# A change to a kernel

A Trainium2 kernel in raw Bass. Each change is traced through the code before it is run; then its result is given, and at the end why.

## The inputs

From the reference program:

~~~python
D_MODEL = 2048
BATCH = 1
SEQ = 256
DEPTH = 2
EPS = 1e-6
POOL_WINDOWS = (2, 4, 8, 16)
POOL_GROUPS = len(POOL_WINDOWS)
POOL_WIDTH = D_MODEL // 2
POOL_GC = POOL_WIDTH // POOL_GROUPS
DSA_HEADS = 16
DSA_HEAD_DIM = 64
DSA_WIDTH = DSA_HEADS * DSA_HEAD_DIM
IDX_HEADS = 16
IDX_DIM = 64
DSA_MAX_TOPK = 256
Q_BLOCK = 128
SWA_Q_HEADS = 32
SWA_KV_HEADS = 4
SWA_HEAD_DIM = 64
SWA_WIDTH = SWA_Q_HEADS * SWA_HEAD_DIM
WINDOW = 128
NUM_BUCKETS = 32
MAX_DISTANCE = 1024
BIAS_HEADS = 32
EVEN_SPLITS = (POOL_WIDTH, POOL_WIDTH,
               DSA_WIDTH, DSA_HEAD_DIM, DSA_HEAD_DIM,
               DSA_WIDTH,
               IDX_HEADS * IDX_DIM, IDX_DIM, IDX_HEADS)
EVEN_IN = sum(EVEN_SPLITS)
EVEN_OUT_IN = POOL_WIDTH + DSA_WIDTH
ODD_SPLITS = (SWA_WIDTH, SWA_KV_HEADS * SWA_HEAD_DIM, SWA_KV_HEADS * SWA_HEAD_DIM, SWA_WIDTH)
ODD_IN = sum(ODD_SPLITS)
DEPTH_2 = 1
N_HEADS = 8
HEAD_DIM = 128
ATTN_W = N_HEADS * HEAD_DIM
MOBA_BLOCK = 256
MOBA_TOPK = 3
LRU_CONV = 4
def setup_inputs(seed=0):
    out = dict(first_inputs(seed))
    for name, value in second_inputs(seed + 1).items():
        if name != "x":
            out[name + "_2"] = value
    return out
def setup_inputs(seed=0):
    import zlib
    import numpy as np
    out = dict(_drawn_inputs(seed))
    spreads = {}
    factors = {'even_norm': 2.721,
     'even_pool_scale': 5.976,
     'even_q_gain': 8.0,
     'even_k_gain': 8.0,
     'odd_norm': 8.0,
     'odd_q_gain': 8.0,
     'odd_k_gain': 8.0,
     'odd_sinks': 8.775,
     'norm_mix_g_2': 12.13,
     'gate_b_2': 30.915,
     'rel_table_2': 200.0,
     'lru_ba_2': 200.0,
     'lru_bx_2': 200.0,
     'norm_mlp_g_2': 110.139,
     'final_g_2': 21.78,
     'lru_conv_b_2': 64.0,
     'lru_lambda_2': 26.472,
     'w_attn_o_2': 7.786,
     'lru_conv_w_2': 8.0,
     'lru_wa_2': 8.0,
     'lru_wx_2': 8.0,
     'w_lru_o_2': 8.0}
    for name, (base, spread) in spreads.items():
        noise = np.random.default_rng([zlib.crc32(name.encode()), seed]).standard_normal(out[name].shape)
        drawn = base * np.exp(spread * noise) if base else spread * noise
        out[name] = jnp.asarray(drawn.astype(out[name].dtype))
    for name, factor in factors.items():
        out[name] = (out[name] * factor).astype(out[name].dtype)
    return out
~~~

## The kernel

This version passes the check below. Parts that the changes do not touch are left out, as marked.

~~~python
import math
from contextlib import ExitStack, contextmanager
import numpy as np
import concourse.bass as bass
from concourse import mybir
F32 = mybir.dt.float32
F32R = mybir.dt.float32r
ALU = mybir.AluOpType
ACT = mybir.ActivationFunctionType
AX_X = mybir.AxisListType.X
P = 128
T = 256
D = 2048
NT = D // P
HALF = NT // 2
UNIT = HALF * T
EPS = 1e-6
# ... lines 18 to 23 stand in the diff
MHD = 128
TOPK = 64
TAKEN = -3.0e38
FUTURE = -1.0e38
ROWS = 384
# ... lines 29 to 47 left out
WIDE = 512
ROUNDS = D // WIDE
LAST_SUBS = 4
# ... lines 51 to 59 left out
class Count:
    def __init__(self, sem):
        self.sem, self.base, self.i, self.step = sem, 0, None, 0
    @property
    def value(self):
        return self.base if self.i is None else self.i * self.step + self.base
    def add(self, n=1):
        self.base += n
        return self.value
@contextmanager
def loop(eng, n, steps):
    starts = [c.base for c, _ in steps]
    with eng.Fori(0, n) as i:
        for c, step in steps:
            c.i, c.step = i, step
        yield i
    for (c, step), start in zip(steps, starts):
        assert c.base == start + step, (c.sem, c.base - start, step)
        c.base, c.i = start + n * step, None
class Attention:
# ... lines 80 to 93 left out
    def n_flushes(self, u):
        return sum(last for *_, last in self.units[:u])
# ... lines 96 to 111 left out
BEFORE = {}
# ... lines 113 to 117 left out
def build(nc, x_in, w_in, small_in_dram, tables_in, onehot_in, const_in, final_in, gate_in, out):
    n_subs = w_in.shape[0]
    bias_rows = nc.dram_tensor("bias_rows", [DSA_HEADS + SWA_HEADS + MOBA_HEADS, ROWS], F32, kind="Internal")
    place = [-(-nc.sbuf_base // 64) * 64]
    def fixed(name, shape, dt=F32):
        t = nc.alloc_sbuf_tensor_at(name, shape, dt, offset=place[0])
        place[0] += -(-4 * int(np.prod(shape[1:])) // 32) * 32
        assert place[0] <= nc.sbuf_usable_end, (name, place[0])
        return t
    def view(name, shape, offset, dt=F32):
        return nc.alloc_sbuf_tensor_at(name, shape, dt, offset=offset)
    with ExitStack() as ctx:
# ... lines 130 to 138 stand in the diff
        g_at = place[0]
        G2 = fixed("G2", [P, NT, 2, T], F32R)
        GH, GL = G2[:, :, 0, :], G2[:, :, 1, :]
        s_at = place[0]
        S = fixed("S", [P, 8 * HALF, T])
        small = fixed("small", [P, N_SMALL])
        ident = fixed("ident", [P, P])
        ones = fixed("ones", [P, P])
        pair = fixed("pair", [P, 2])
        rs = fixed("rs", [P, T])
        rs_tok = fixed("rs_tok", [P, 2])
        SQACC = fixed("SQACC", [P, 2, T])
        LO = fixed("LO", [P, 2, T])
        pts_at = place[0]
        pts = fixed("pts", [P, 2, 512])
        TF = fixed("TF", [P, 512])
        o_sb = fixed("o_sb", [P, 512])
        rq_at = place[0]
        rq = fixed("rq", [P, 64])
        neg_max = fixed("neg_max", [P, 4, 4])
        sums = fixed("sums", [P, 2, 8])
        r_sums = fixed("r_sums", [P, 8])
        sink_d = fixed("sink_d", [P, 4, 4])
        sink_e = fixed("sink_e", [P, 2, 8])
        q_var = fixed("q_var", [P, 2, 16])
        gg = fixed("gg", [P, 2])
# ... lines 165 to 171 left out
        TABS = view("TABS", [33, 96], unit(7) + 4 * 3 * ROWS)
        SQTMP = view("SQTMP", [P, 2, T], pts_at)
        ONEHOT = view("ONEHOT", [33, 3, ROWS], unit(6))
        ROWS_SB = view("ROWS_SB", [32, 3, ROWS], unit(7))
        EA, EB, KT1, IKT = S[:, 40, :], S[:, 41, :], S[:, 42, :], S[:, 43, :]
        V1 = view("V1", [P, 2, P], unit(5) + 16 * T)
        IW = view("IW", [P, 2, P], unit(5) + 20 * T)
        SCORE = view("SCORE", [P, 384], unit(5) + 24 * T)
        TOP8 = view("TOP8", [P, 2, 8], unit(5) + 30 * T)
        INV = view("INV", [P, 4, 16], unit(5) + 30 * T + 64)
        RELU = view("RELU", [P, 2, 512], gunit(0))
        SQ1 = view("SQ1", [P, HALF, T], gunit(1))
        KSQ1 = view("KSQ1", [P, T], gunit(0) + 16 * T)
        RK1 = view("RK1", [P, T], gunit(0) + 20 * T)
        WINDOW = [view(f"WINDOW{k}", [P, HALF, T], gunit(k)) for k in range(2)]
        K2 = view("K2", [P, 4, T], unit(4))
        V2 = view("V2", [P, 2, 2, P], unit(4) + 16 * T)
        KV2 = view("KV2", [P, 4, T], unit(5))
        KSQ2 = view("KSQ2", [P, 2, T], unit(5) + 16 * T)
        RK2 = view("RK2", [P, 2, T], unit(5) + 24 * T)
        SQ2 = view("SQ2", [P, 4, T], unit(7))
        V3 = view("V3", [P, 2, HALF, P], gunit(3))
        SC2 = view("SC2", [P, HALF, 2, T], unit(5), F32R)
        SCH, SCL = SC2[:, :, 0, :], SC2[:, :, 1, :]
        XC2 = view("XC2", [P, HALF, 2, T], gunit(2), F32R)
        XCH, XCL = XC2[:, :, 0, :], XC2[:, :, 1, :]
        LRU_I = view("LRU_I", [P, HALF, T], gunit(2))
        LRU_A = view("LRU_A", [P, HALF, T], gunit(3))
        LRU_A2 = view("LRU_A2", [P, HALF, T], pts_at)
        LRU_M = S[:, 24:32, :]
        XC = S[:, 56:64, :]
        SP8 = view("SP8", [P, 8, HALF], rq_at)
        MIX = view("MIX", [P, 2, D], s_at)
        SG = view("SG", [P, 2, WIDE], s_at + 4 * 16 * T)
        YT = view("YT", [P, 2, WIDE], s_at + 4 * 20 * T)
        GATE_B = [view(f"GATE_B{k}", [P, D], s_at + 4 * t * T) for k, t in enumerate((24, 56, 32))]
        UT = S[:, 0:2, :]
        UU = S[:, 4:6, :]
        XT = view("XT", [P, 2, D], s_at + 4 * 32 * T)
        GAIN = view("GAIN", [P, D], s_at + 4 * 48 * T)
        Y = view("Y", [P, 2, D], s_at + 4 * 16 * T)
        SQ_OUT = view("SQ_OUT", [P, 2 * ROUNDS, WIDE], h_at)
        PART = view("PART", [P, 2, ROUNDS], s_at + 4 * 12 * T)
        LAST_RS = view("LAST_RS", [P, 2, 4], s_at + 4 * 13 * T)
        LBUF = {a: view(f"L{n}", [P, 2, 4, T], o) for n, (a, o) in
                enumerate(((DSA, unit(7)), (SWA, unit(5)), (MOBA, gunit(2))))}
        BBUF = {a: view(f"B{n}", [P, 2, 4, T], o) for n, (a, o) in
                enumerate(((DSA, unit(6)), (SWA, unit(6)), (MOBA, unit(7))))}
        GP = ctx.enter_context(nc.psum_tensor("GP", [P, 2, 4, T], F32))
        LOG = ctx.enter_context(nc.psum_tensor("LOG", [P, 2, 512], F32))
        PT = ctx.enter_context(nc.psum_tensor("PT", [P, 4, P], F32))
        OP = ctx.enter_context(nc.psum_tensor("OP", [P, 512], F32))
        def gate_sums(gate, n):
            if gate == 0:
                return LOG[:, n // 2, (n % 2) * T:(n % 2 + 1) * T]
# ... lines 227 to 233 stand in the diff
        consts_in = sem("consts_in")
        first_left = sem("first_left")
        gain_in, small_in, sq0_ready = sem("gain_in"), sem("small_in"), sem("sq0_ready")
        x_in_sem = [sem(f"x_in{k}") for k in range(4)]
        hh_ready, hl_ready = sem("hh_ready"), sem("hl_ready")
        gh_ready, gl_ready = sem("gh_ready"), sem("gl_ready")
        sq_ready, ssq_done = sem("sq_ready"), sem("ssq_done")
        var_ready, std_ready = sem("var_ready"), sem("std_ready")
        gate_ready = sem("gate_ready")
        dve_step, pool_step, act_step = sem("dve_step"), sem("pool_step"), sem("act_step")
        consts_set = sem("consts_set")
        rows_done, rows_copied, rows_stored = sem("rows_done"), sem("rows_copied"), sem("rows_stored")
        bias_in = [sem("bias_in0"), sem("bias_in1")]
        idx_ready, idx_free, relu_used = sem("idx_ready"), sem("idx_free"), sem("relu_used")
        score_ready, score_causal = sem("score_ready"), sem("score_causal")
        log_ready, log_free = sem("log_ready"), sem("log_free")
        max_ready, p_ready = sem("max_ready"), sem("p_ready")
        pt_ready, pt_taken, pv_done = sem("pt_ready"), sem("pt_taken"), sem("pv_done")
        o_ready, ot_ready, ot_taken, gated = sem("o_ready"), sem("ot_ready"), sem("ot_taken"), sem("gated")
        out_ready, out_done, last_squares = sem("out_ready"), sem("out_done"), sem("last_squares")
        xt_ready, xt_taken, gain_last, last_rs = sem("xt_ready"), sem("xt_taken"), sem("gain_last"), sem("last_rs")
        half_done, half_added, third_ready = sem("half_done"), sem("half_added"), sem("third_ready")
        mix_ready, mix_turned = sem("mix_ready"), sem("mix_turned")
        gate_b_in = [sem(f"gate_b_in{k}") for k in range(3)]
        q2_squared, q2_summed, q2_taken = sem("q2_squared"), sem("q2_summed"), sem("q2_taken")
        silu1, silu2, kv_head_ready = sem("silu1"), sem("silu2"), sem("kv_head_ready")
        once = {n: sem(n) for n in (
# ... lines 261 to 264 left out
            "sp_ready", "lru_taken", "decays", "a_squared", "m2_ready", "mult_ready", "gelu_ready",
            "lru_ready")}
        block = ctx.enter_context(nc.Block())
        @block.sync
        def _(sp):
# ... lines 270 to 279 stand in the diff
                sp.wait_ge(third_ready, h + 1)
                sp.wait_ge(out_ready, 2 * h + 2)
                sp.dma_start(out[:, h, 2 * WIDE:], Y[:, h, 2 * WIDE:]).then_inc(out_done, 16)
            sp.wait_ge(out_done, 16 * 4)
        @block.tensor
        def _(pe):
            sub, blk = Count(subs_used), Count(psum_free)
            pt_free = [None]
            def three(o, wh, wl, r2, start, stop):
                pe.matmul(o, wh, r2[:, 0, :], start=start, stop=False, skip_group_check=True)
                high = pe.matmul(o, wh, r2[:, 1, :], start=False, stop=False, skip_group_check=True)
                return high, pe.matmul(o, wl, r2[:, 0, :], start=False, stop=stop, skip_group_check=True)
            def by_halves(o, w, r, start, stop):
                for m in range(2):
                    c = slice(HD * m, HD * m + HD)
                    mm = pe.matmul(o[c], w[:, c], r, start=start, stop=stop, skip_group_check=True)
# ... lines 296 to 302 stand in the diff
                elif blk.base >= 2:
                    pe.wait_ge(psum_free, blk.value - 1)
                blk.add()
                return blk.base - 1
            def gemm(R2, nkt=NT, k0=0, ready=None, tiles=None, tick=None, after={}):
                ps = halves_of(open_block())
                for group in [(j,) for j in range(nkt // 4)] if ready or tiles is not None else [range(nkt // 4)]:
                    for i, j in enumerate(group):
                        if ready is not None:
                            done, before, step = ready
                            pe.wait_ge(done, before + step * (j + 1))
                        pe.wait_ge(hi_ready, sub.value + i + 1)
                        wh = WH[:, (sub.base + i) % AHEAD].rearrange("p (k n) -> p k n", k=4)
                        for k in range(4):
                            if tiles is not None:
                                pe.wait_ge(hl_ready, tiles + 4 * j + k + 1)
                            for n in range(2):
                                mm = pe.matmul(ps[:, n], wh[:, k, n * P:(n + 1) * P], R2[:, k0 + 4 * j + k],
                                               start=(j == 0 and k == 0), stop=False, skip_group_check=True)
                        mm.then_inc(highs_used, 1)
# ... lines 323 to 329 stand in the diff
                                               R2[:, k0 + 4 * j + k, 0, :], start=False,
                                               stop=(4 * j + k == nkt - 1), skip_group_check=True)
                        mm.then_inc(subs_used, 1)
                        sub.add()
                        if j in after:
# ... lines 335 to 337 left out
            def by_token(R2=G2, n=8, k0=0, first=None, tiles=None, after={}, last=False):
                ps = GP[:, open_block() % 2].rearrange("p (h n) t -> p h (n t)", h=2)
                def held(part, h, w, j, k, start=False, stop=False):
                    return pe.matmul(ps[:, h], R2[:, k0 + 2 * j + k, part, h * P:(h + 1) * P], w[:, k],
                                     start=start, stop=stop, skip_group_check=True)
                def highs(slot, j, h, k):
                    w = WH[:, slot].rearrange("p (k n) -> p k n", k=2)
                    held(0, h, w, j, k, start=(j == 0 and k == 0))
                    return held(1, h, w, j, k)
                def lows(slot, j, h):
                    w = WL[:, slot].rearrange("p (k n) -> p k n", k=2)
                    for k in range(2):
                        mm = held(0, h, w, j, k, stop=(j == n - 1 and k == 1))
                    return mm
                for j in range(n - LAST_SUBS if last else n):
                    if first is not None:
                        pe.wait_ge(gl_ready, first + j)
                    pe.wait_ge(hi_ready, sub.value + 1)
                    for k in range(2):
                        if tiles is not None:
                            pe.wait_ge(hl_ready, tiles + 2 * j + k + 1)
# ... lines 359 to 367 stand in the diff
                        after[j]()
# ... lines 369 to 379 stand in the diff
                            mm.then_inc(half_done, 1)
            def gemm_pair(R2, tiles, waits, tick):
                halves, n = [], 0
                for b, pairs in ((0, range(6)), (1, range(6)), (0, (6, 7)), (1, (6, 7))):
                    if pairs[0] == 0:
                        halves.append(GP[:, open_block() % 2])
# ... lines 386 to 394 stand in the diff
                                c = slice(m * P, (m + 1) * P)
                                high, mm = three(halves[b][:, m], wh[:, k, c], wl[:, k, c], R2[:, kt],
                                                 start=(j == 0 and k == 0 and m % 2 == 0), stop=(j == 7 and k == 1))
                        high.then_inc(highs_used, 1)
                        mm.then_inc(subs_used, 1)
                        sub.add()
                        tick(n)
                        n += 1
            def gemms(n, R2):
                with loop(pe, n, [(sub, 4 * AHEAD), (blk, 4)]):
                    for _ in range(4):
# ... lines 406 to 411 left out
            def transposes(src, wait, done, free):
# ... lines 413 to 415 left out
                for b, ap in enumerate(src):
                    mm = pe.transpose(PT[:, b, :], ap, ident[:, :])
                mm.then_inc(done, 1)
                pt_free[0] = free
            def attend(a, tick, q_of, k_of, v_of):
                u0, bank0, pk0, f0 = BEFORE[a]
                L = LBUF[a]
                for u, d, flush in reversed(a.due(tick)):
                    chunk, qt, _ = a.units[u]
                    nk, packs = P * (qt + 1), a.packs(u)
                    bank, pk, fl = bank0 + a.n_banks(u), pk0 + a.n_packs(u), f0 + a.n_flushes(u)
                    if d == 0:
# ... lines 428 to 430 left out
                        for m, b in turns if a.hd == HD else sorted(turns, key=lambda t: t[1]):
                            h = a.banks(u)[b][m]
                            mm = pe.matmul(LOG[:, (bank + b) % 2, m * nk:(m + 1) * nk],
                                           q_of(4 * chunk + h, qt), k_of(4 * chunk + h, nk),
                                           start=True, stop=True, skip_group_check=True)
                            if m == 1:
                                mm.then_inc(log_ready, 1)
# ... lines 438 to 441 left out
                    if d - 6 in range(len(packs)):
# ... lines 443 to 446 left out
                        for b, (h, kt) in enumerate(packs[k]):
                            c = (4 * (chunk % a.per) + h) * a.hd
                            mm = by_halves(OP[:, c:c + a.hd], pts[:, (pk + k) % 2, b * P:(b + 1) * P],
                                           v_of(4 * chunk + h, kt), start=(c == 0 and kt == 0), stop=(kt == qt))
                        mm.then_inc(pv_done, 1)
# ... lines 452 to 454 left out
            def bias_tables():
                pe.wait_ge(consts_in, 16 * 4)
                pe.wait_ge(psum_free, 1)
                for k, o in enumerate((LOG[0:32, 0, 0:ROWS], LOG[32:64, 1, 0:ROWS], OP[64:96, 0:ROWS])):
                    mm = pe.matmul(o, TABS[0:33, 32 * k:32 * k + 32], ONEHOT[0:33, k, :], start=True, stop=True)
                mm.then_inc(rows_done, 1)
# ... lines 461 to 466 left out
            def index(n):
# ... lines 468 to 473 left out
                for m, h0 in enumerate(even):
                    for b in range(2):
                        h, r = h0 + b, slice(HD * b, HD * b + HD)
                        mm = pe.matmul(LOG[:, b, m * nk:(m + 1) * nk],
                                       S[r, h // 2, qt * P:(qt + 1) * P], IKT[r, 0:nk],
                                       start=True, stop=True, skip_group_check=True)
                        if m == len(even) - 1:
                            mm.then_inc(idx_ready, 1)
            def tick1(n):
# ... lines 483 to 496 left out
                if n == L1_QUERIES + 2:
                    pe.wait_ge(once["q1_squared"], 1)
                    pe.wait_ge(idx_free, 12)
                    for qt in range(2):
                        for t in range(HALF):
                            c = DSA_HEADS * qt + 2 * t
                            mm = by_halves(LOG[:, 1, c:c + 2], SQ1[:, t, qt * P:(qt + 1) * P], pair[:, :],
                                           start=True, stop=True)
                    mm.then_inc(once["q1_summed"], 1)
                if n == DSA.at[0]:
                    pe.wait_ge(once["dsa_operands"], 1)
                attend(DSA, n, half_rows(lambda h: HALF + h // 2),
                       lambda h, nk: KT1[HD * (h % 2):HD * (h % 2) + HD, 0:nk],
                       lambda h, kt: V1[:, kt, HD:2 * HD])
            for b in range(20):
                gemm(H2, tick=lambda j: tick1(4 * b + j))
# ... lines 513 to 521 stand in the diff
                            c = slice(n * P, (n + 1) * P)
                            kt = 4 * half + 2 * g + k
                            high, mm = three(ps[:, 2 * g + n], wh[:, g, k, c], wl[:, g, k, c], G2[:, kt],
                                       start=(k == 0 and n == 0), stop=(k == 1))
                high.then_inc(highs_used, 1)
                mm.then_inc(subs_used, 1)
                sub.add()
                tick1(L1_POOL + half)
            gemm_pair(G2, L1_OUT_TILES, (2, 4, 5, 6), lambda n: tick1(L1_POOL + 2 + n))
            gemms(1, G2)
            gemm(H2, tiles=16)
            ssq(1)
            gemm(H2)
            def tick2(n):
# ... lines 536 to 538 left out
                if n == 4:
                    pe.wait_ge(once["ksq2"], 1)
                    pe.wait_ge(log_free, BEFORE[SWA][1])
                    for a in range(2):
                        r = slice(HD * a, HD * a + HD)
                        mm = pe.matmul(LOG[r, 0, :].rearrange("p (a t) -> p a t", a=2), ones[r, 0:HD],
                                       KSQ2[r, :, :], start=True, stop=True, skip_group_check=True)
                    mm.then_inc(once["ksq2_summed"], 1)
# ... lines 547 to 551 left out
                if n in L2_SUMS:
# ... lines 553 to 555 left out
                    for qt in range(2):
                        for t in range(4):
                            c = 8 * qt + 2 * t
                            mm = by_halves(PT[:, 0, c:c + 2], SQ2[:, t, qt * P:(qt + 1) * P], pair[:, :],
                                           start=True, stop=True)
                    mm.then_inc(q2_summed, 1)
                    pt_free[0] = (q2_taken, j + 1)
            for b in range(16):
                gemm(H2, tick=lambda j: tick2(4 * b + j))
            gemm_pair(G2, range(NT), (8, 10, 12, 14), lambda n: tick2(64 + n))
            gemms(1, G2)
            by_token(H2, tiles=32, after={3: lambda: ssq(2)})
            by_token(H2)
            gemms(2, H2)
# ... lines 570 to 573 left out
                       lambda h, nk: S[:, HALF + h, 0:nk], lambda h, kt: V3[:, kt, h, :])
            def lru_gates(half):
                if half == 0:
                    pe.wait_ge(once["xc_lo"], 1)
                    pe.wait_ge(log_free, BEFORE[MOBA][1] + MOBA.n_banks(4))
# ... lines 579 to 589 stand in the diff
                sub.add()
            for b in range(20):
                gemm(H2, tick=lambda j: tick3(4 * b + j))
# ... lines 593 to 602 stand in the diff
            for q in range(ROUNDS):
                by_token(H2, after={3 + 2 * h: lambda h=h: turn_mix(q - 1, h) for h in range(2)} if q else {})
                pe.wait_ge(once["sc_lo1"], 1)
                by_token(SC2, 4)
            gemm(G2, ready=(gl_ready, 19, 2), after={h: lambda h=h: turn_mix(3, h) for h in range(2)})
# ... lines 608 to 610 left out
            gemm(H2, tiles=48)
# ... lines 612 to 616 left out
            for n in range(1, 8):
                gemm(H2)
                turn(n)
            for g in range(4):
                if g:
                    gemms(2, H2)
                by_token(first=28 + 8 * g)
                by_token()
                by_token()
                by_token(last=(g == 3))
# ... lines 627 to 642 stand in the diff
            def block_splits(tick=None, subs=4):
                if tick:
                    splits(2)
                    tick(0)
                    splits(2)
# ... lines 648 to 652 left out
            def leave_low(subs):
                act.wait_ge(subs_used, used.add(subs))
                if blk.base:
                    act.wait_ge(psum_free, blk.value)
                blk.add()
                act.activation(LO[:, :, :], halves_of(blk.base - 1)[:, :, 1, :], ACT.Copy).then_inc(lo_taken, 1)
            def wide_splits(n, tick=None):
                splits(n, tick)
                used.add(n)
                blk.add()
# ... lines 663 to 667 left out
            def h_hi(gain, t0, n, ready):
                act.wait_ge(*ready)
                for k in range(n):
                    act.activation(HH[:, bass.ds(t0 + k, 1), :], X[:, bass.ds(t0 + k, 1), :], ACT.Copy,
                                   scale=small[:, bass.ds(t0 + (SMALL[gain] + k), 1)]).then_inc(hh_ready, 1)
            def paired_residual_blocks(gain, tick):
                wide_splits(14, tick)
                first = (psum_free, blk.value)
# ... lines 676 to 678 left out
                used.add(2)
                blk.add()
                second = (psum_free, blk.value)
# ... lines 682 to 684 left out
                used.add(4)
                blk.add()
                h_hi(gain, 8, 2, (psum_free, blk.value))
                for t0 in (10, 12, 14):
                    wide_splits(4)
                    h_hi(gain, t0, 2, (psum_free, blk.value))
            def mix_hi(q, h):
                act.wait_ge(mix_turned, 2 * q + h + 1)
                act.activation(GH[:, 4 * q:4 * q + 4, h * P:(h + 1) * P], PT[:, :, :], ACT.Copy).then_inc(gh_ready, 1)
# ... lines 694 to 697 left out
            def attend(a, tick):
                u0, _, pk0, f0 = BEFORE[a]
# ... lines 700 to 702 left out
                for u, d, flush, chunk, qt, fl in due:
                    if d - 5 in range(len(a.packs(u))):
# ... lines 705 to 708 left out
                        act.activation(pts[:, k % 2, :].rearrange("p (b q) -> p b q", b=4), PT[:, :, :],
                                       ACT.Copy).then_inc(pt_taken, 1)
                    if flush == 2:
# ... lines 712 to 714 left out
                        act.activation(TF[:, :].rearrange("p (b q) -> p b q", b=4), PT[:, :, :],
                                       ACT.Copy).then_inc(ot_taken, 1)
# ... lines 717 to 728 left out
                for u, d, flush, chunk, qt, fl in due:
                    if flush == a.high_at(u):
                        t0 = 4 * (a.n_flushes(u) // 2) + (HALF if a is DSA else 0)
                        act.wait_ge(ot_taken if a is MOBA else gated, fl + 1)
                        act.activation(GH[:, t0:t0 + 4, qt * P:(qt + 1) * P],
                                       TF[:, :].rearrange("p (b q) -> p b q", b=4), ACT.Copy).then_inc(gh_ready, 1)
            act.dma_start(small[:, 0:NT], small_in_dram[:, 0:NT]).then_inc(gain_in, 16)
            act.wait_ge(consts_set, 1)
            act.activation(gg[:, 0:1], ones[:, 0:1], ACT.Copy).then_inc(act_step, 1)
# ... lines 738 to 755 left out
            def tick1(n):
# ... lines 757 to 773 left out
                if n in L1_SILU:
                    half = L1_SILU.index(n)
                    act.wait_ge(psum_free, 15 + 2 * half)
                    g = S[:, 16 + 4 * half:20 + 4 * half, :]
                    act.activation(g, g, ACT.Silu).then_inc(silu1, 1)
                if n == L1_POOL - 5:
                    act.wait_ge(once["pooled"], 1)
                    act.activation(GH[:, 0:8, :], S[:, 0:8, :], ACT.Copy).then_inc(once["pooled_hi"], 1)
                if n in (L1_POOL - 8, L1_POOL):
                    half = n // L1_POOL
                    act.wait_ge(psum_free, L1_PROJ - 2 + 2 * half)
# ... lines 785 to 788 left out
            for half in range(2):
                wide_splits(1, lambda j: tick1(L1_POOL + half))
                act.wait_ge(psum_free, blk.value)
# ... lines 792 to 834 left out
            def sc_hi(half):
                act.wait_ge(once[f"sc_ready{half}"], 1)
                t = slice(4 * half, 4 * half + 4)
                act.activation(SCH[:, t, :], S[:, 16 + 4 * half:20 + 4 * half, :], ACT.Copy)\
                   .then_inc(once[f"sc_hi{half}"], 1)
            def tick3(n):
                attend(MOBA, n)
                if n == L3_CONV + 16:
                    act.wait_ge(once["xc_ready"], 1)
                    act.activation(XCH[:, :, :], XC, ACT.Copy).then_inc(once["xc_hi"], 1)
# ... lines 845 to 847 left out
                if n == L3_GATES:
                    act.wait_ge(subs_used, lru_subs[0])
# ... lines 850 to 852 left out
                if n == L3_GATES + 8:
                    act.wait_ge(subs_used, lru_subs[1])
# ... lines 855 to 877 left out
                if n == L3_LRU + 17:
                    act.wait_ge(once["lru_ready"], 1)
                    act.activation(GH[:, 8:16, :], S[:, 32:40, :], ACT.Copy).then_inc(gh_ready, 1)
# ... lines 881 to 883 left out
            for b in range(20):
                block_splits(lambda j: tick3(4 * b + j))
                if 4 * b + 4 in (L3_GATES, L3_GATES + 8):
                    splits(1)
                    used.add(1)
                    lru_subs.append(sub.base - AHEAD)
            sc_hi(1)
            def gates():
# ... lines 892 to 901 stand in the diff
                wide_splits(4)
            residual_blocks("g_mlp")
            def hidden_hi(t0):
                act.wait_ge(psum_free, blk.value)
                act.activation(GH[:, bass.ds(t0, 2), :], UT, ACT.Square)
                act.activation(UU, UT, ACT.Square).then_inc(gh_ready, 1)
            def take_turned(n):
                q, h = n // 2, n % 2
                act.wait_ge(xt_ready, n + 1)
                act.activation(XT[:, h, WIDE * q:WIDE * q + WIDE].rearrange("p (b t) -> p b t", b=4), PT[:, :, :],
                               ACT.Copy).then_inc(xt_taken, 1)
# ... lines 913 to 915 left out
            for g in range(4):
# ... lines 917 to 923 left out
                        hidden_hi(2 * b)
                        take_turned(b)
                else:
                    with loop(act, 2, rounds) as i:
                        for b in range(4):
# ... lines 929 to 935 stand in the diff
                splits(min(8, n_subs - sub.base))
                blk.add()
                for h in range(2):
                    act.wait_ge(*((psum_free, blk.value) if h else (half_added, q + 1)))
                    last_square(q, h)
                    if q == ROUNDS - 1:
# ... lines 942 to 944 left out
                        act.activation(Y[:, h, c], Y[:, h, c], ACT.Copy, scale=LAST_RS[:, h, 2:3])\
                           .then_inc(third_ready, 1)
        @block.vector
        def _(dve):
            sub, used, blk = Count(lo_ready), Count(subs_used), Count(psum_free)
            hh, gh, gr, steps_n = Count(hh_ready), Count(gh_ready), Count(gate_ready), Count(dve_step)
            std, lo = Count(std_ready), Count(lo_taken)
            adds = [(sub, 16), (used, 16), (blk, 4), (steps_n, 4)]
# ... lines 953 to 963 stand in the diff
                        tick(j)
            def block_splits(tick):
                tick(0)
                tick(1)
                splits(2)
# ... lines 969 to 971 left out
            def step(ins):
                ins.then_inc(dve_step, 1)
                dve.wait_ge(dve_step, steps_n.add())
            def block_done(n):
                dve.wait_ge(subs_used, used.add(n))
                blk.add()
                return GP[:, (blk.base - 1) % 2]
            def whole(dst, n=4):
                used.add(n)
                dve.wait_ge(lo_taken, lo.add())
                blk.add()
                return dve.tensor_tensor(dst, halves_of(blk.base - 1)[:, :, 0, :], LO[:, :, :], ALU.add)
# ... lines 984 to 988 left out
            def variance(src, n, var, ready):
                dve.wait_ge(*ready)
# ... lines 991 to 998 left out
            def rsqrt(src, n, var, tmp, y, ready):
                variance(src, n, var, ready)
# ... lines 1001 to 1003 left out
            def h_lo(gain, t0, n):
                for k in range(n):
                    s = bass.ds(t0 + k, 1)
                    dve.wait_ge(hh_ready, hh.add())
                    dve.scalar_tensor_tensor(out=HL[:, s, :], in0=X[:, s, :],
                                             scalar=small[:, bass.ds(t0 + (SMALL[gain] + k), 1)],
                                             in1=HH[:, s, :].bitcast(F32), op0=ALU.mult, op1=ALU.subtract)\
                       .then_inc(hl_ready, 1)
            def g_lo(dst, src, hi):
                dve.wait_ge(gh_ready, gh.add())
                dve.tensor_tensor(dst, src, hi.bitcast(F32), ALU.subtract).then_inc(gl_ready, 1)
# ... lines 1015 to 1025 left out
            def add_tokens(q, half=None):
                ps = block_done(8).rearrange("p (h n) t -> p h (n t)", h=2)
                for h in range(2):
                    x = XT[:, h, bass.ds(WIDE * q, WIDE)]
                    ins = dve.tensor_tensor(x, ps[:, h], x, ALU.add)
                    if half is not None and h == 0:
                        ins.then_inc(half, 1)
# ... lines 1033 to 1062 left out
            def attend(a, tick, scale, gate=None, mask=None):
# ... lines 1064 to 1088 left out
                for u, d, flush, chunk, qt, fl in due:
                    if gate is not None and flush == a.gate_at(u):
                        g = a.n_flushes(u) // 2
                        dve.wait_ge(gate, g + 1)
# ... lines 1093 to 1208 left out
            for half in range(2):
                ps = block_done(1)
                dve.wait_ge(once["silu_pool"], half + 1)
# ... lines 1212 to 1225 left out
            def tick2(n):
# ... lines 1227 to 1242 left out
                if n in L2_VAR:
                    j = L2_VAR.index(n)
                    variance(PT[:, 0, 0:16], HD, q_var[:, 0, :], (q2_summed, j + 1))
                    dve.wait_ge(var_ready, std.base + 1)
                    dve.sem_inc(q2_taken, 1)
                attend(SWA, n, lambda h, qt: rq[:, 16 * (h // 8) + 8 * qt + h % 8:16 * (h // 8) + 8 * qt + h % 8 + 1],
                       gate=silu2)
# ... lines 1250 to 1294 left out
            def sc_product(half):
                sb, conv = S[:, 16 + 4 * half:20 + 4 * half, :], S[:, 48 + 4 * half:52 + 4 * half, :]
                dve.wait_ge(psum_free, L3_BLOCKS - 2 + 2 * half)
                dve.tensor_tensor(sb, sb, conv, ALU.mult)\
                   .then_inc(once[f"sc_ready{half}"], 1)
            def sc_lo(half):
                dve.wait_ge(once[f"sc_hi{half}"], 1)
                t = slice(4 * half, 4 * half + 4)
                dve.tensor_tensor(SCL[:, t, :], S[:, 16 + 4 * half:20 + 4 * half, :], SCH[:, t, :].bitcast(F32),
                                  ALU.subtract).then_inc(once[f"sc_lo{half}"], 1)
# ... lines 1305 to 1364 left out
            for b, t0 in enumerate(8 * u + 2 * k for u in (3, 5, 6, 4, 2) for k in range(4)):
                block_splits(lambda j: tick3(4 * b + j))
                times_rs(S[:, t0:t0 + 2, :])
                if 4 * b + 4 in (L3_GATES, L3_GATES + 8):
                    splits(1)
                    used.add(1)
# ... lines 1371 to 1373 left out
            def mix_block(branch, q, tick=None):
                c = bass.ds(WIDE * q, WIDE)
                splits(8, tick)
                ps = block_done(8).rearrange("p (h n) t -> p h (n t)", h=2)
                for h in range(2):
                    ins = dve.scalar_tensor_tensor(out=SG[:, h, :], in0=ps[:, h], scalar=rs_tok[:, h:h + 1],
                                                   in1=GATE_B[branch][:, c], op0=ALU.mult, op1=ALU.add)
                ins.then_inc(psum_free, 1)
                splits(4)
                ps = block_done(4).rearrange("p (h n) t -> p h (n t)", h=2)
                dve.wait_ge(gate_ready, gr.add())
                for h in range(2):
                    y = YT[:, h] if branch else MIX[:, h, c]
                    ins = dve.tensor_tensor(y, ps[:, h], SG[:, h, :], ALU.mult)
                    if h:
                        ins.then_inc(psum_free, 1)
                    if branch:
                        if h:
                            dve.wait_ge(psum_free, blk.value)
                        else:
                            step(ins)
                        ins = dve.tensor_tensor(MIX[:, h, c], MIX[:, h, c], y, ALU.add)
                    if branch == 2:
# ... lines 1397 to 1404 stand in the diff
            residual_blocks("g_mlp")
            def hidden(t0):
                step(whole(UT))
                dve.scalar_tensor_tensor(out=UT, in0=UT, scalar=0.0, in1=rs_of(2), op0=ALU.max, op1=ALU.mult)\
                   .then_inc(psum_free, 1)
                g_lo(GL[:, bass.ds(t0, 2), :], UU, GH[:, bass.ds(t0, 2), :])
            for g in range(4):
# ... lines 1412 to 1418 left out
                else:
                    with loop(dve, 2, rounds + [(gh, 4)]) as i:
# ... lines 1421 to 1425 left out
                if g < 3:
                    with loop(dve, 2, [(sub, 16), (used, 16), (blk, 2)]) as i:
# ... lines 1428 to 1446 left out
            for q in range(ROUNDS - 1):
                splits(min(8, n_subs - sub.base))
# ... lines 1449 to 1452 left out
            dve.wait_ge(psum_free, blk.value)
            step(last_gain(ROUNDS - 2))
            for h in range(2):
                dve.wait_ge(*((subs_used, used.value + 8) if h else (half_done, 1)))
# ... lines 1457 to 1461 left out
        def _(pool):
            steps_n = Count(pool_step)
            def step(ins):
                ins.then_inc(pool_step, 1)
                pool.wait_ge(pool_step, steps_n.add())
            def squares(n, ready, groups=4):
                if n:
                    pool.wait_ge(ssq_done, n)
                for j in range(groups):
                    pool.wait_ge(*ready(j))
# ... lines 1472 to 1562 left out
def weight_stream(a):
# ... lines 1564 to 1579 left out
    xr, gr, sb, sc, sx = (blocks(w, r(3072 + 1024 * k, 1024)) for k in range(5))
    ga, gx = (f[n].reshape(2, 4, P, P).transpose(0, 2, 1, 3).reshape(2, P, 512) for n in ("lru_wa_2", "lru_wx_2"))
    gates = np.concatenate([ga, gx], axis=2)
    subs += [xr, sc, sx, gates[:1], gr[:8], gates[1:], gr[8:], sb]
    for k, n in enumerate(("w_attn_o_2", "w_lru_o_2", "w_sc_o_2")):
        gates = blocks(w, r(8192 + D * k, D), WIDE).reshape(4, 8, P, SUB)
# ... lines 1586 to 1623 left out
~~~

## The check

Each version is built for the chip and then run in the instruction-level simulator with its race detector on. The run must end, and the outputs must be finite and agree with the reference within bounds. A version can fail by a data race, a semaphore race, a deadlock, NaN or inf, wrong values, a read of memory that it has not written, or a refusal by the build. The simulator fills memory that was never written with NaN and refuses most reads of bytes that still belong to an earlier tile.

## Change 1, to the kernel above

~~~diff
--- before.py
+++ after.py
@@ -18,6 +18,7 @@
 NEG = -1.0e30
 SUB = 1024
 AHEAD = 4
+RING = 8
 BLK = 4 * P
 DSA_HEADS, SWA_HEADS, MOBA_HEADS = 16, 32, 8
 HD = 64
@@ -130,9 +131,10 @@
         def sem(name):
             return ctx.enter_context(nc.semaphore(name))
         X = fixed("X", [P, NT, T])
-        RAW = fixed("RAW", [P, AHEAD, SUB])
+        ring_at = place[0]
+        RAW = fixed("RAW", [P, RING, SUB])
+        WL = view("WL", [P, RING, SUB], ring_at, F32R)
         WH = fixed("WH", [P, AHEAD, SUB], F32R)
-        WL = fixed("WL", [P, AHEAD, SUB], F32R)
         h_at = place[0]
         H2 = fixed("H2", [P, NT, 2, T], F32R)
         HH, HL = H2[:, :, 0, :], H2[:, :, 1, :]
@@ -227,7 +229,7 @@
             return OP[:, (n % 2) * T:(n % 2 + 1) * T] if n >= 2 else PT[:, 2 * n:2 * n + 2, :].rearrange("p b q -> p (b q)")
         def halves_of(block):
             return GP[:, block % 2].rearrange("p (n h) t -> p n h t", h=2)
-        raw_full = [sem(f"raw_full{k}") for k in range(AHEAD)]
+        raw_full = [sem(f"raw_full{k}") for k in range(RING)]
         hi_ready, lo_ready, subs_used = sem("hi_ready"), sem("lo_ready"), sem("subs_used")
         highs_used = sem("highs_used")
         psum_free, lo_taken = sem("psum_free"), sem("lo_taken")
@@ -270,10 +272,12 @@
             for k in range(AHEAD):
                 sp.dma_start(X[:, 4 * k:4 * k + 4, :], x_in[:, 4 * k:4 * k + 4, :]).then_inc(x_in_sem[k], 16)
                 sp.dma_start(RAW[:, k, :], w_in[k]).then_inc(raw_full[k], 16)
-            with sp.Fori(1, n_subs // AHEAD) as i:
-                for k in range(AHEAD):
-                    sp.wait_ge(lo_ready, AHEAD * i + (k + 1 - AHEAD))
-                    sp.dma_start(RAW[:, k, :], w_in[AHEAD * i + k]).then_inc(raw_full[k], 16)
+            for k in range(AHEAD, RING):
+                sp.dma_start(RAW[:, k, :], w_in[k]).then_inc(raw_full[k], 16)
+            with sp.Fori(1, n_subs // RING) as i:
+                for k in range(RING):
+                    sp.wait_ge(subs_used, RING * i + (k + 1 - RING))
+                    sp.dma_start(RAW[:, k, :], w_in[RING * i + k]).then_inc(raw_full[k], 16)
             for h in range(2):
                 sp.wait_ge(out_ready, 2 * h + 1)
                 sp.dma_start(out[:, h, 0:2 * WIDE], Y[:, h, 0:2 * WIDE]).then_inc(out_done, 16)
@@ -296,7 +300,7 @@
                 return mm
             def take_sub():
                 pe.wait_ge(lo_ready, sub.value + 1)
-                return sub.base % AHEAD
+                return sub.base % AHEAD, sub.base % RING
             def open_block():
                 if blk.base == 2 and blk.i is None:
                     pe.wait_ge(first_left, 1)
@@ -323,7 +327,7 @@
                         if tick and j % 2:
                             tick(j // 2)
                     for j in group:
-                        wl = WL[:, take_sub()].rearrange("p (k n) -> p k n", k=4)
+                        wl = WL[:, take_sub()[1]].rearrange("p (k n) -> p k n", k=4)
                         for k in range(4):
                             for n in range(2):
                                 mm = pe.matmul(ps[:, n, 1, :], wl[:, k, n * P:(n + 1) * P],
@@ -359,9 +363,9 @@
                         for h in range(2):
                             mm = highs(sub.base % AHEAD, j, h, k)
                     mm.then_inc(highs_used, 1)
-                    take_sub()
+                    _, low = take_sub()
                     for h in range(2):
-                        mm = lows(sub.base % AHEAD, j, h)
+                        mm = lows(low, j, h)
                     mm.then_inc(subs_used, 1)
                     sub.add()
                     if j in after:
@@ -369,11 +373,11 @@
                 if last:
                     for h in range(2):
                         for i in range(LAST_SUBS):
-                            j, slot = n - LAST_SUBS + i, (sub.base + i) % AHEAD
+                            j, slot, low = n - LAST_SUBS + i, (sub.base + i) % AHEAD, (sub.base + i) % RING
                             pe.wait_ge(lo_ready, sub.value + i + 1)
                             for k in range(2):
                                 highs(slot, j, h, k)
-                            mm = lows(slot, j, h)
+                            mm = lows(low, j, h)
                             if h:
                                 mm.then_inc(subs_used, 1)
                         if h == 0:
@@ -386,9 +390,9 @@
                     for j in pairs:
                         if b == 0 and j % 2 == 0:
                             pe.wait_ge(gl_ready, waits[j // 2])
-                        slot = take_sub()
+                        slot, low = take_sub()
                         wh = WH[:, slot].rearrange("p (k n) -> p k n", k=2)
-                        wl = WL[:, slot].rearrange("p (k n) -> p k n", k=2)
+                        wl = WL[:, low].rearrange("p (k n) -> p k n", k=2)
                         for k in range(2):
                             kt = tiles[2 * j + k]
                             for m in range(4):
@@ -513,9 +517,9 @@
             for half in range(2):
                 ps = GP[:, open_block() % 2]
                 pe.wait_ge(once["pooled_lo"], 1)
-                slot = take_sub()
+                slot, low = take_sub()
                 wh = WH[:, slot].rearrange("p (g k n) -> p g k n", g=2, k=2)
-                wl = WL[:, slot].rearrange("p (g k n) -> p g k n", g=2, k=2)
+                wl = WL[:, low].rearrange("p (g k n) -> p g k n", g=2, k=2)
                 for g in range(2):
                     for k in range(2):
                         for n in range(2):
@@ -579,11 +583,11 @@
                     pe.wait_ge(*pt_free[0])
                 else:
                     pe.wait_ge(once["lru_taken"], 1)
-                slot = take_sub()
+                slot, low = take_sub()
                 for gate in range(2):
                     for n in range(4):
                         c = slice((4 * gate + n) * P, (4 * gate + n + 1) * P)
-                        high, mm = three(gate_sums(gate, n), WH[:, slot, c], WL[:, slot, c], XC2[:, 4 * half + n],
+                        high, mm = three(gate_sums(gate, n), WH[:, slot, c], WL[:, low, c], XC2[:, 4 * half + n],
                                    start=(n % 2 == 0), stop=True)
                 high.then_inc(highs_used, 1)
                 mm.then_inc(subs_used, 1)
@@ -593,10 +597,11 @@
                 if 4 * b + 4 in (L3_GATES, L3_GATES + 8):
                     lru_gates((4 * b + 4 - L3_GATES) // 8)
             for B2, k0, ready in ((G2, 0, (gl_ready, 18)), (G2, HALF, (gl_ready, 19))):
-                with loop(pe, 4, [(sub, 3 * AHEAD), (blk, 2)]):
-                    by_token(H2)
-                    pe.wait_ge(*ready)
-                    by_token(B2, 4, k0)
+                with loop(pe, 2, [(sub, 3 * RING), (blk, 4)]):
+                    for _ in range(2):
+                        by_token(H2)
+                        pe.wait_ge(*ready)
+                        by_token(B2, 4, k0)
             def turn_mix(q, h):
                 transposes([MIX[:, h, WIDE * q + b * P:WIDE * q + (b + 1) * P] for b in range(4)],
                            (mix_ready, 2 * q + h + 1), mix_turned, (gl_ready, 20 + 2 * q + h))
@@ -627,16 +632,17 @@
         @block.scalar
         def _(act):
             sub, blk = Count(hi_ready), Count(psum_free)
-            raw = [Count(raw_full[k]) for k in range(AHEAD)]
+            raw = [Count(raw_full[k]) for k in range(RING)]
             var, used = Count(var_ready), Count(subs_used)
-            rounds = [(sub, 16), (blk, 4), (used, 16)] + [(c, 16 * 4) for c in raw]
+            rounds = [(sub, 16), (blk, 4), (used, 16)] + [(c, 16 * 2) for c in raw]
             def splits(n, tick=None):
                 for j in range(n):
-                    slot = sub.base % AHEAD
-                    act.wait_ge(raw_full[slot], raw[slot].add(16))
+                    slot, full = sub.base % AHEAD, sub.base % RING
+                    act.wait_ge(raw_full[full], raw[full].add(16))
                     if sub.i is not None or sub.base >= AHEAD:
                         act.wait_ge(highs_used, sub.value - (AHEAD - 1))
-                    act.activation(WH[:, slot], RAW[:, slot], ACT.Copy).then_inc(hi_ready, 1)
+                        act.wait_ge(lo_ready, sub.value - (AHEAD - 1))
+                    act.activation(WH[:, slot], RAW[:, full], ACT.Copy).then_inc(hi_ready, 1)
                     sub.add()
                     if tick:
                         tick(j)
@@ -892,10 +898,11 @@
                 act.wait_ge(psum_free, blk.value)
                 act.activation(SG[:, :, :], SG[:, :, :], ACT.Sigmoid).then_inc(gate_ready, 1)
             for branch in range(2):
-                with loop(act, 4, [(sub, 12), (blk, 2), (used, 12)] + [(c, 16 * 3) for c in raw]):
-                    wide_splits(8)
-                    gates()
-                    wide_splits(4)
+                with loop(act, 2, [(sub, 24), (blk, 4), (used, 24)] + [(c, 16 * 3) for c in raw]):
+                    for _ in range(2):
+                        wide_splits(8)
+                        gates()
+                        wide_splits(4)
             for q in range(ROUNDS):
                 wide_splits(8, lambda j: mix_hi(q - 1, j // 2 - 1) if q and j in (3, 5) else None)
                 gates()
@@ -929,7 +936,7 @@
                             block_splits()
                             hidden_hi(8 * i + 2 * b)
                 if g < 3:
-                    with loop(act, 2, [(sub, 16), (blk, 2), (used, 16)] + [(c, 16 * 4) for c in raw]):
+                    with loop(act, 2, [(sub, 16), (blk, 2), (used, 16)] + [(c, 16 * 2) for c in raw]):
                         for _ in range(2):
                             wide_splits(8)
             for q in range(ROUNDS):
@@ -953,11 +960,9 @@
             rounds = adds + [(lo, 4)]
             def splits(n, tick=None):
                 for j in range(n):
-                    slot = sub.base % AHEAD
+                    low = sub.base % RING
                     dve.wait_ge(hi_ready, sub.value + 1)
-                    if sub.i is not None or sub.base >= AHEAD:
-                        dve.wait_ge(subs_used, sub.value - (AHEAD - 1))
-                    dve.tensor_tensor(WL[:, slot], RAW[:, slot], WH[:, slot].bitcast(F32), ALU.subtract)\
+                    dve.tensor_tensor(WL[:, low], RAW[:, low], WH[:, sub.base % AHEAD].bitcast(F32), ALU.subtract)\
                        .then_inc(lo_ready, 1)
                     sub.add()
                     if tick:
@@ -1397,8 +1402,9 @@
                         ins.then_inc(mix_ready, 1)
             for branch in range(2):
                 dve.wait_ge(gate_b_in[branch], 16)
-                with loop(dve, 4, [(sub, 12), (used, 12), (blk, 2), (gr, 1)] + [(steps_n, 1)] * branch) as i:
-                    mix_block(branch, i)
+                with loop(dve, 2, [(sub, 24), (used, 24), (blk, 4), (gr, 2)] + [(steps_n, 2)] * branch) as i:
+                    for k in range(2):
+                        mix_block(branch, 2 * i + k)
             dve.wait_ge(gate_b_in[2], 16)
             for q in range(ROUNDS):
                 mix_block(2, q, lambda j: mix_lo(q - 1, j // 2 - 1) if q and j in (3, 5) else None)
~~~

### Trace

1. Hunks in order.
- Constants: `RING = 8`.
- Buffers: `RAW` goes from 4 to 8 slots. `WL` becomes an F32R view of the same bytes, and `WH` keeps 4 slots.
- Semaphores: `raw_full` goes from 4 to 8.
- SP: slots 4..7 are preloaded, and the loop steps by 8 and waits on `subs_used` instead of `lo_ready`.
- PE: `take_sub` returns two slots, and `gemm`, `by_token`, the `last` branch, `gemm_pair`, the pool product and `lru_gates` take WL from the ring. The mix loop becomes 2 trips of 24 subs.
- ACT: it reads the RAW ring slot and gains a wait on `lo_ready`. The raw steps become 16*2 per 16 subs, and the mix loop has 2 trips.
- DVE: it subtracts in place, loses its `subs_used` wait, and its mix loop has 2 trips.

2. Space. Before, three buffers of 4 × 1024 × 4 = 16384 bytes gave 49152. After, RAW takes 32768 and WH 16384, again 49152. `ring_at` is the place at which `RAW` is put, so the view covers exactly the same bytes. `h_at` and later offsets stay put.

3. SP counts. Trip i=1, k=0 loads sub 8 into slot 0 after `subs_used` ≥ 1, so sub 0's low product is finished. Trip i=50, k=3 loads sub 403 after ≥ 396, so sub 395, the last user of slot 3, is finished. Each slot has its own semaphore and at most one DMA in flight. The Trainium skill's DMA page says that only the full 16 means landed; ACT waits for the full multiple.

4. Does `n_subs // 8` leave a tail unloaded? Count PE consumption.
- Layer 1: 20 gemms make 80, pool 2, `gemm_pair` 16, `gemms(1)` 16: 114.
- Layer 2: 8 + 64 + 16 + 16 = 104, running 218.
- Layer 3: by_token 16, `gemms(2)` 32, 20 gemms 80, gates 2: 130, running 348.
- Mix: 96 + 48 = 144, running 492.
- Output projection, 2048 columns: 32. MLP: 4 × 32 hidden plus 4 × 32 by_token = 256.

The total is 780, which is 4 modulo 8, and that would starve subs 776..779.

5. That total must be corrected. `EVEN_IN` is 5·1024 + 64 + 64 + 64 + 16 = 5328, while 20 blocks cover 5120 columns. The other 208 columns need one more block of 256, hence 4 subs. `bias_tables` waits `psum_free` ≥ 1, and the gate's SiLU waits `15 + 2 * half`; 15 = 1 + 12 + 2, which fits one block before the twenty. Its call is in left-out lines (461 to 466 or nearby). The total is then 784 = 98 · 8, and the last trip i=97 loads subs 776..783. The call itself is not printed, so some doubt remains.

6. Static slots inside loops. `sub.base % 8` is right only if each loop's sub step is a multiple of 8. `gemms` steps by 4 * AHEAD = 16. The PE mix loop steps by 3 * RING = 24, and its body is 2 × (8 + 4) = 24. ACT and DVE rounds step by 16, and their mix loops by 24. The old 12 would have broken this; all three engines were changed. Single subs for pool and gates lie outside loops and shift every engine's base alike.

7. Assertions of `loop`. On ACT, 16 subs touch each ring slot twice, giving 32 = 16 * 2; 24 subs touch each three times, giving 48. On DVE, two `mix_block` calls give `blk` 4, `used` 24, `gr` 2, and `steps_n` 2 for branch 1 through the one `step(ins)` at h=0. Branch 0 has none. PE's `blk` rises 4. `2 * i + k` gives q = 0,1 then 2,3, and `bass.ds(WIDE * q, WIDE)` takes that register expression as it took i.

8. In-place subtraction. DVE waits `hi_ready` ≥ n+1, which ACT raises after its read of RAW for sub n. So ACT's read precedes DVE's overwrite, and DVE sees landed data through ACT's `raw_full` wait. Input and output have the same addresses, element for element. The Vector page's hazard with shifted overlap belongs to 2-port modes; fp32 `tensor_tensor` runs at 1×, and the shift is zero. DVE writes through the F32R name `WL`, the name PE reads. Both inputs start at partition 0, one quadrant.

9. Does DVE overwrite a low part PE still needs? The removed wait was `subs_used` ≥ n-3, for a 4-slot WL. Slot n % 8 last held sub n-8. SP reloads it only after `subs_used` ≥ n-7, and DMA, `raw_full`, ACT, `hi_ready`, DVE follow in a chain. Sub 8: PE finishes sub 0, SP loads, ACT splits, DVE writes. This closes.

10. WH slot reuse. Sub n overwrites the high part of n-4. PE readers: `highs_used` ≥ n-3. DVE reader: formerly implied by the RAW reload; now RAW comes from 8 back, so that no longer protects it. The new `act.wait_ge(lo_ready, sub.value - (AHEAD - 1))` does: at n=4 it asks ≥ 1, after DVE read WH slot 0. The wait has the same guard as the old one, including within loops.

11. Deadlock. ACT's wait for `lo_ready` ≥ n-3 equals what the old SP reload imposed. ACT's wait for `subs_used` ≥ n-7 through SP was also implied before, through DVE's wait. DVE waits for less. For `gemm`'s four-sub groups, PE needs hi of four subs and raises `highs_used` before the lows, so ACT can advance. In the `last` branch PE needs lo of 780..783, which fit four WH slots, and the earlier highs are used. `splits(min(8, n_subs - sub.base))` stops at 784. No cycle appears.

12. Did other DVE writes lean on the removed wait? After splits, `block_done` waits `subs_used`, `whole` waits `lo_taken`, `h_lo` waits `hh_ready`, `g_lo` waits `gh_ready`. `MIX` and `SG` writes follow `block_done`. For g>0, `hidden_hi` waits `psum_free`, which follows the prior `add_tokens`. Bodies at 1064 to 1208 and 1305 to 1364 are left out, so hidden reliance there stays open. ACT's knowledge of PE progress is unchanged at n-7.

13. Remaining readers. In `by_token`, `_, low = take_sub()` happens before `sub.add()`, so both slots name the current sub. In `last`, both moduli use `sub.base + i`. `gemm` passes `[1]`, pool and gates use `low`. Every printed WL use was converted.

14. Weighing: the printed lines show no certain fault. The riskiest access is ACT's write of WH over DVE's late read, closed by the new `lo_ready` wait; next is PE's WL read against the DMA reload, closed by `subs_used`. Left over are the inferred four subs of step 5 (a hang if absent) and unseen DVE ticks (a race). The forecast is a pass.

Verdict before the run: it passes the check (chance of passing: 84 in 100).

### Result

The version passed the check.

## Why change 1 passed

A near version failed with a data race:

~~~text
RaceCondition: Single-core race (core 0)
WRITE(WH_52) without proper synchronization with prior op READ(WH_52) which is DVE instruction #5, but this WRITE is only synchronized with DVE instructions through #4.
Prior Instruction I-16925 : DVE TensorTensor wait:S[hi_ready]>=1 out=[dt.float32r@WL_51_set:[[8192, 128], [1, 1024]]] in=[dt.float32@RAW_50_set:[[8192, 128], [1, 1024]], dt.float32@WH_52_set:[[4096, 128], [1, 1024]]] op=AluOpType.subtract  update:S[lo_ready]++1
[cut]
~~~

From that version to this one:

~~~diff
--- before.py
+++ after.py
@@ -642,4 +642,5 @@
                     if sub.i is not None or sub.base >= AHEAD:
                         act.wait_ge(highs_used, sub.value - (AHEAD - 1))
+                        act.wait_ge(lo_ready, sub.value - (AHEAD - 1))
                     act.activation(WH[:, slot], RAW[:, full], ACT.Copy).then_inc(hi_ready, 1)
                     sub.add()
~~~

The weakest place is the reuse of the four-slot `WH`. DVE reads it in the subtraction that forms `WL`, and ACT overwrites it four subs later. In the kernel before the change, SP reloaded `RAW` for sub n only after `lo_ready` reached n-3. ACT's `raw_full` wait therefore also proved that DVE had finished with sub n-4's `WH`.

With `RING = 8`, slots 4 to 7 are preloaded with no wait, and later reloads reach back eight subs, so that proof is gone. `highs_used` covers only PE's reads, and in `gemm` and `by_token` PE raises it without first waiting for that sub's low part. The line `act.wait_ge(lo_ready, sub.value - (AHEAD - 1))` restores the order. At sub 4 it asks for 1, which the sub 0 subtraction raises.

The near version lacked exactly this line. Its message names an unsynchronised WRITE of `WH_52` against the DVE read I-16925, which waits `hi_ready>=1` and increments `lo_ready`. That is sub 0's subtraction. The writer is cut from the message and is likely ACT's copy for sub 4.

The deciding rule comes from the code and the message: a slot's writer must be ordered after every reader, and PE and DVE both read `WH`. `RAW`/`WL` reuse is held by SP's wait on `subs_used`.

On a chip. No chip run of this version is shown, and a pass in the simulator leaves that open.

The trace in hindsight. The forecast was right. Step 10 decided it: it saw that the `RAW` reload no longer protects DVE's read of `WH`, and that the new wait asks for 1 at sub 4. Recounted: 114 + 104 + 130 + 144 + 32 + 256 = 780, and 784 = 98 · 8. Sub 403 waits for 396. Step 5 inferred an unprinted block of four subs from 5328 columns, and step 4's 32 subs for the output projection also cover left-out lines. Step 12 left the unseen DVE bodies open. The pass shows that no hang and no reported race came from these in the simulator; it does not print the sub count.

To carry over. When a staging ring is deepened while a second buffer filled from it stays shallow, list every reader of the shallow buffer and find a wait for each at the shallow distance, because the old staging reload may have been the only order for one of them.
